# A change to a kernel

A Trainium2 kernel in Tile. Each change is traced through the code before it is run; then its result is given, and at the end why.

## The inputs

From the reference program:

~~~python
D_MODEL = 1024
BATCH = 1
SEQ = 256
DEPTH = 1
N_MEM = 256
D_MIX = D_MODEL
D_MLSTM = D_MIX // 2
N_MLSTM_HEADS = 4
MLSTM_HEAD_DIM = D_MLSTM // N_MLSTM_HEADS
MLSTM_CHUNK = 128
CONV_WIDTH = 5
D_GMLP = D_MIX - D_MLSTM
N_GMLP_GROUPS = 4
GMLP_GROUP_DIM = D_GMLP // N_GMLP_GROUPS
GMLP_CHUNK = 128
N_GATES = 4 * N_MLSTM_HEADS
PROJ_COLS = 4 * D_MLSTM + N_GATES + 2 * D_GMLP
N_XATTN_HEADS = 4
XATTN_HEAD_DIM = D_MODEL // N_XATTN_HEADS
N_EXPERT_GROUPS = 4
EXPERTS_PER_GROUP = 8
N_EXPERTS = N_EXPERT_GROUPS * EXPERTS_PER_GROUP
TOP_K_IN_GROUP = 2
D_EXPERT = D_MODEL // 2
MOE_BLOCK = 128
RMS_EPS = 1e-6
LN_EPS = 1e-5
NEG_INIT = -1e30
DEPTH_2 = 2
N_BRANCHES = 3
NORM_EPS = 1e-6
D_HYENA = 512
HYENA_EMB_DIM = 33
HYENA_FILTER_ORDER = 64
HYENA_FAST_DECAY_PCT = 0.3
HYENA_SLOW_DECAY_PCT = 1.5
HYENA_DECAY_TARGET = 1e-2
GLA_HEADS = 4
GLA_KEY_DIM = 512
GLA_VALUE_DIM = 512
GLA_HEAD_K = GLA_KEY_DIM // GLA_HEADS
GLA_HEAD_V = GLA_VALUE_DIM // GLA_HEADS
GLA_CHUNK = 64
def setup_inputs(seed=0):
    out = dict(first_inputs(seed))
    for name, value in second_inputs(seed + 1).items():
        if name != "x":
            out[name + "_2"] = value
    return out
def setup_inputs(seed=0):
    import zlib
    import numpy as np
    out = dict(_drawn_inputs(seed))
    spreads = {}
    factors = {'conv_b': 4.993, 'b_rg': 8.0, 'ln_v_b': 5.698}
    for name, (base, spread) in spreads.items():
        noise = np.random.default_rng([zlib.crc32(name.encode()), seed]).standard_normal(out[name].shape)
        drawn = base * np.exp(spread * noise) if base else spread * noise
        out[name] = jnp.asarray(drawn.astype(out[name].dtype))
    for name, factor in factors.items():
        out[name] = (out[name] * factor).astype(out[name].dtype)
    return out
~~~

## The kernel

This version passes the check below. Parts that the changes do not touch are left out, as marked.

~~~python
import math
from collections import deque
from contextlib import ExitStack
from functools import partial
from itertools import chain
import numpy as np
import concourse.bass as bass
import concourse.tile as tile
from concourse import mybir
import concourse._compat as _compat
def _quiet(msg, *args, **kwargs):
    return None
# ... lines 13 to 20 left out
OP = mybir.AluOpType
AX = mybir.AxisListType
PSUM = bass.MemoryType.PSUM
P = 128
D = 1024
S = 256
NE = 32
SLOTS = 64
BIG = 10000.0
# ... lines 30 to 32 left out
NF = 22
TWO_PI = (6.28125, float(np.float32(0.0019350051879882812)), float(np.float32(2 * math.pi - 6.28125 - 0.0019350051879882812)))
def _n_chunks(w):
    K, N = w.shape
    a = w.reshape(K // (2 * P), 2, P, N // 512, 512)
    return _pairs(a.transpose(3, 0, 2, 1, 4).reshape(-1, P, 1024))
def _pairs(a):
    n = a.shape[0]
    return np.ascontiguousarray(a.reshape(n // 2, 2, P, 1024).transpose(0, 2, 1, 3)).reshape(n // 2, P, 2048)
def _t_chunks(w):
    K, N = w.shape
    a = w.reshape(K // P, P, N // P, P)
    a = a.transpose(2, 1, 0, 3).reshape(-1, P, K)
    return _pairs(a) if len(a) > 1 else np.ascontiguousarray(a)
def _cols(v):
    return np.ascontiguousarray(v.reshape(-1, P).T)
NB, NH, NL = 6, 5, 4
PLACES = ("kT", "qk", "mTl", "y", "hTh", "hTl", "mTh")
# ... lines 51 to 66 stand in the diff
                     later=s[:, None] > s[None, :]),
    }
    arrays, places = {}, {}
    for name, parts in tables.items():
        parts = {k: np.broadcast_to(np.asarray(v, np.float32), (P, v.shape[1])) for k, v in parts.items()}
        at = np.cumsum([0] + [v.shape[1] for v in parts.values()])
        arrays[name] = np.ascontiguousarray(np.concatenate(list(parts.values()), 1))
        places[name] = {k: (int(n), v.shape[1]) for n, (k, v) in zip(at, parts.items())}
    return arrays, places
_CONST, CST = _constants()
def _tables():
    t, n = np.arange(S), 2 * S
    o = {}
    f = np.arange(S)
# ... lines 81 to 83 left out
    dft = np.concatenate([cos, sin], 1)
    o["dft"] = dft.reshape(2, P, n).transpose(1, 0, 2).reshape(P, -1)
# ... lines 86 to 88 left out
    o["idft"] = inv.reshape(4, P, S).transpose(1, 0, 2).reshape(P, -1)
    band, count = np.zeros((4, S, S)), np.zeros((4, S), np.float32)
    for g, w in enumerate(POOL_WINDOWS):
# ... lines 92 to 97 left out
    o["inv_count"] = (np.float32(1.0) / count).reshape(1, -1)
    o["band"] = band.reshape(4, 2, P, S).transpose(2, 1, 0, 3).reshape(P, -1)
    tp = np.linspace(0.0, 1.0, S, dtype=np.float32)[:, None]
# ... lines 101 to 103 left out
    o["decay"] = np.exp(-tp * np.abs(deltas)).reshape(2, P, 512).transpose(1, 0, 2).reshape(P, -1)
# ... lines 105 to 108 left out
    o["zpos"] = np.concatenate([tp, np.cos(ang), -np.sin(ang)], 1).T
# ... lines 110 to 115 left out
for _n in ("dft", "idft"):
    _hi = _short(_TABLES[_n])
    _TABLES[_n + "_parts"] = np.ascontiguousarray(np.concatenate([_hi, _short(_TABLES[_n] - _hi)], 1))
def _prepare(i):
    o = dict(_CONST)
    o["x"] = i["x"][0].reshape(2, P, D)
    o["mem"] = i["mem"][0].reshape(2, P, D)
    for n in ("g_mix", "g_xattn", "g_mem", "g_moe", "g_head"):
        o[n] = i[n]
    o["ln_v"] = np.concatenate([i["ln_v_g"], i["ln_v_b"]], 1)
# ... lines 126 to 132 left out
    for n, at in enumerate((0, 64, 32, 96)):
        g[:, at:at + 4] = w[:, 2048 + 4 * n:2052 + 4 * n]
        gb[at:at + 4, 0] = i["gate_b"][0, 4 * n:4 * n + 4]
# ... lines 136 to 138 left out
    o["w_gv"] = _n_chunks(w[:, 2576:3088])
    o["conv_w"] = np.ascontiguousarray(i["conv_w"][0, :, 0].reshape(5, 8, P).transpose(2, 1, 0)).reshape(P, 40)
    o["conv_b"] = _cols(i["conv_b"][0])
    o["w_s"] = np.ascontiguousarray(i["w_s"][0].transpose(2, 0, 1)).reshape(P, 512)
    o["b_s"] = np.ascontiguousarray(i["b_s"][0].T)
    o["w_out"] = _n_chunks(i["w_out"][0])
    o["w_q_x"] = _t_chunks(i["w_q_x"][0])
    o["w_k_x"] = _t_chunks(i["w_kv_x"][0][:, :1024])
    o["w_v_x"] = _n_chunks(i["w_kv_x"][0][:, 1024:])
    o["w_o_x"] = _n_chunks(i["w_o_x"][0])
# ... lines 149 to 157 stand in the diff
    o["filt"][:33, :S] = o.pop("zpos")
    o["filt_c"] = np.empty((P, 8), np.float32)
    for l in range(2):
        def p(n):
            return i[n + "_2"][l]
        w = p("w_in")
        o[f"w_hy{l}"] = _t_chunks(w[:, :1536])
        o[f"w_qk{l}"] = _t_chunks(w[:, 1536:2560])
        o[f"w_v{l}"] = _n_chunks(w[:, 2560:3072])
        o[f"w_g{l}"] = _n_chunks(w[:, 3072:3584])
        o[f"w_lr{l}"] = _t_chunks(np.concatenate([w[:, 3584:3616]] * 4, 1))
        o[f"w_pool{l}"] = _n_chunks(w[:, 3616:4128])
        o[f"w_gate{l}"] = _n_chunks(w[:, 4128:])
# ... lines 171 to 173 left out
        for n in ("hy", "ffn"):
            c = p(n + "_conv_w")
            k = c.shape[1] // P
            o[f"{n}_conv_w{l}"] = np.ascontiguousarray(c.reshape(3, k, P).transpose(2, 1, 0)).reshape(P, 3 * k)
            o[f"{n}_conv_b{l}"] = _cols(p(n + "_conv_b"))
        f = o["filt"][:, S + 3 * 64 * l:]
        f[:33, :64], f[:, 64:192] = p("hy_filt_w1"), np.concatenate([p("hy_filt_w2")] * 2, 1)
        o[f"filt_w3{l}"] = np.ascontiguousarray(p("hy_filt_w3").reshape(64, 2, 512).transpose(1, 0, 2)).reshape(P, 512)
        c = np.stack([p("hy_filt_b1"), p("hy_filt_freq1"), p("hy_filt_b2"), p("hy_filt_freq2")], 1)
        o["filt_c"][:, 4 * l:4 * l + 4] = np.concatenate([c] * 2)
        gw = np.zeros((32, 1024), np.float32)
        gw[:16, :512], gw[16:, 512:] = p("gla_gate_w2")
        o[f"gate_w2{l}"] = np.concatenate([gw] * 4)
        o[f"gate_b{l}"] = _cols(p("gla_gate_b").reshape(1024))
        o[f"pool_w{l}"] = np.ascontiguousarray(p("pool_w").transpose(1, 0, 2)).reshape(P, 512)
        o[f"pool_s{l}"] = _cols(p("pool_scale"))
        o[f"w_br{l}"] = np.concatenate([_n_chunks(p("w_br_" + n)) for n in ("pool", "gla", "hyena")])
        o[f"w_out{l}"] = _n_chunks(p("w_out"))
        up = p("ffn_w_up").reshape(D, 2, NF, P).transpose(0, 2, 1, 3).reshape(D, 2 * NF * P)
        o[f"w_up_n{l}"], o[f"w_up{l}"] = _n_chunks(up[:, :512]), _t_chunks(up[:, 512:])
        o[f"w_down{l}"] = _pairs(p("ffn_w_down").reshape(NF, P, D))
    return o
class Kernel:
    def __init__(self, nc, tc, ins, out):
        self.nc, self.tc, self.ins, self.out = nc, tc, ins, out
        self.stream, self.loads, self.splits, self.pos, self.streaming = [], 0, 0, 0, False
# ... lines 200 to 204 left out
    def weights(self, name, n, parts=None):
        if self.streaming:
            self.pos += 1
            self.ahead(min(self.pos - 1 + NH, self.most))
            return self.ready.popleft()
        w = min(1024, self.ins[name].shape[2])
        raw = self.raw(w)
        self.nc.sync.dma_start(raw, self.ins[name][n // 2][:, n % 2 * 1024:][:, :w])
        if self.first_block:
            with self.tc.high_priority(200):
                return self.parts(raw)
        return self.parts(raw, parts)
# ... lines 217 to 222 left out
    def load(self):
        if self.loads < len(self.stream):
            name, n = self.stream[self.loads]
            if name == "w_v0" and n == 0:
                self.gains = [self.bcast(g, pool=self.experts, tag="XT", bufs=6) for g in ("g_final", "norm_mix_pre0")]
# ... lines 228 to 230 left out
            self.raws.append(raw)
            self.nc.sync.dma_start(raw, self.ins[name][n])
            self.loads += 1
    def ahead(self, n):
        while self.splits < min(n, 2 * len(self.stream)):
            raw = self.raws[0]
            self.ready.append(self.parts(raw[:, self.splits % 2 * 1024:][:, :1024]))
            self.splits += 1
            if self.splits % 2 == 0:
                self.raws.popleft()
# ... lines 241 to 252 left out
    def tp(self):
        return self.psum.tile([P, 512], F32, name="tp", tag="tp", bufs=2)
    def misc(self):
        return self.psum.tile([P, 512], F32, name="misc", tag="misc", bufs=2)
    def mm3(self, out, xh, xl, wh, wl, x_stationary, start, stop):
        mm = self.nc.tensor.matmul
        if x_stationary:
            mm(out, xh, wh, start=start, stop=False)
            mm(out, xh, wl, start=False, stop=False)
            mm(out, xl, wh, start=False, stop=stop)
        else:
            mm(out, wh, xh, start=start, stop=False)
            mm(out, wh, xl, start=False, stop=False)
            mm(out, wl, xh, start=False, stop=stop)
# ... lines 267 to 271 left out
    def dense_n(self, xT, name, block, nk, consume, apart=False, held=None, tiles=(0, 1)):
        ps = {t: self.acc() for t in tiles}
        n = nk // 2
        ws = {}
        order = [(h, t) for t in tiles for h in range(n)] if apart else [(h, t) for h in range(n) for t in tiles]
        for h, t in order:
            if h not in ws:
                ws[h] = held[h] if held else self.weights(name, block * n + h)
            wh, wl = ws[h]
            tok = slice(t * P, t * P + P)
            for k in range(2):
                kk = 2 * h + k
                col = slice(k * 512, k * 512 + 512)
                self.mm3(ps[t], xT[0][:, kk, tok], xT[1][:, kk, tok], wh[:, col], wl[:, col], True,
# ... lines 286 to 288 left out
    def dense_t(self, xT, name, chunks, consume):
        hi, lo = xT
        ps = self.acc().rearrange("p (j s) -> p j s", s=S)
        for j, chunk in enumerate(chunks):
            wh, wl = self.weights(name, chunk)
# ... lines 294 to 297 left out
    def bcast(self, name, row=0, n=D, pool=None, tag="gbc", bufs=None):
# ... lines 299 to 349 left out
            xg = self.junk.tile([P, D], F32, name="xn", bufs=2)
# ... lines 351 to 358 left out
    def run(self):
        nc, tc = self.nc, self.tc
        with ExitStack() as ctx:
# ... lines 362 to 379 left out
            with tc.tile_pool(name="b1", bufs=1, reuse_waits="tile") as outer, ExitStack() as moe:
# ... lines 381 to 390 left out
    def block1(self, outer, moe):
        nc, tc = self.nc, self.tc
        mm = nc.tensor.matmul
        x = self.x
        with ExitStack() as ctx:
# ... lines 396 to 404 left out
            self.features(outer.tile([P, 2048], F32, name="features", tag="kT"))
# ... lines 406 to 442 left out
            one = a.tile([P, 1], F32, name="one")
            nc.gpsimd.memset(one, 1.0)
            one = one.to_broadcast([P, S])
# ... lines 446 to 461 left out
            for c in range(4):
                def conv(ps, c=c):
                    for j in range(2):
# ... lines 465 to 467 left out
                        for tap, (o, i) in {0: (slice(2, S), slice(0, S - 2)), 1: (slice(1, S), slice(0, S - 1)),
                                            3: (slice(0, S - 1), slice(1, S)), 4: (slice(0, S - 2), slice(2, S))}.items():
                            nc.vector.scalar_tensor_tensor(y[:, o], ps[:, j, i], cw[:, n, tap:tap + 1], y[:, o],
                                                           op0=OP.mult, op1=OP.add)
                self.dense_t(hT, "w_qk", (2 * c, 2 * c + 1), conv)
            for c in range(2):
                nc.scalar.activation(qk[:, 4 * c:4 * c + 4], qk[:, 4 * c:4 * c + 4], AF.Silu)
# ... lines 475 to 477 left out
            for h in range(4):
                E = a.tile([P, 2, 384], F32, name="E", bufs=2)
                pM = self.misc()
                for d in range(2):
                    r = 32 * d + h
                    mm(pM[:, d * S:(d + 1) * S], self.ident[:, r:r + 1].to_broadcast([P, P]), M, start=True, stop=True)
                for d in range(2):
# ... lines 485 to 490 left out
                    nc.vector.scalar_tensor_tensor(E[:, d, :S], mb, uc[:, whole, 0, r:r + 1], cap,
                                                   op0=OP.add, op1=OP.min)
                    nc.vector.scalar_tensor_tensor(E[:, d, S:], mb[:, th], uc[:, half, 0, r:r + 1], cap[:, dg],
                                                   op0=OP.add, op1=OP.min)
                nc.scalar.activation(E, E, AF.Exp)
                pq = self.misc()
# ... lines 497 to 506 left out
                for t in range(2):
                    pv = self.misc()
# ... lines 509 to 521 left out
                    nc.scalar.activation(hs[:, t, h], f[:, :P], AF.Copy, scale=den[:, 0:1])
                    nc.vector.scalar_tensor_tensor(hs[:, t, h], b[:, :P], den[:, 1:2], hs[:, t, h],
                                                   op0=OP.mult, op1=OP.add)
                    jk = self.junk.tile([P, 512], F32, name="sq")[:, :P]
# ... lines 526 to 536 left out
            ws = a.tile([P, 4, P], F32, name="ws")
            nc.sync.dma_start(ws.rearrange("p a b -> p (a b)"), self.ins["w_s"])
            bs = a.tile([P, 4], F32, name="bs")
            nc.sync.dma_start(bs, self.ins["b_s"])
            def gvn(t, ps):
# ... lines 542 to 547 left out
                nc.vector.tensor_scalar(mv[:, 1:2], mv[:, 1:2], 1e-5, None, op0=OP.add)
# ... lines 549 to 555 left out
            for t in range(2):
                ps = self.misc()
                for g in range(4):
                    mm(ps[:, g * P:(g + 1) * P], ws[:, g], gv[:, t, g * P:(g + 1) * P], start=True, stop=True)
                for g in range(4):
                    gs = slice(g * P, (g + 1) * P)
                    yg = y[:, t, 512 + g * P:512 + (g + 1) * P]
                    nc.vector.scalar_tensor_tensor(yg, ps[:, gs], bs[:, g:g + 1], yg, op0=OP.add, op1=OP.mult)
            nc.vector.tensor_scalar(ss8, ss8, P * EPS, None, op0=OP.add)
# ... lines 565 to 571 left out
            for c in range(4):
                self.dense_t(mT, "w_k_x", (2 * c, 2 * c + 1), lambda ps, c=c: nc.scalar.activation(kT[:, 2 * c:2 * c + 2], ps, AF.Copy))
            yT = tuple(outer.tile([P, 8, S], F32R, name="yT", tag="hT" + n) for n in "hl")
            for t in range(2):
                self.to_T(y[:, t], *yT, t)
            qT_in, fill = self.norm("g_xattn", self.norms, "h")
            def residual(c, then=None):
                def f(t, ps):
                    h = x[:, t, c * 512:(c + 1) * 512]
                    nc.vector.tensor_add(h, ps, h)
                    if then:
                        then(t, x[:, t])
                return f
            self.dense_n(yT, "w_out", 0, 8, residual(0))
            self.dense_n(yT, "w_out", 1, 8, residual(1, fill), True)
# ... lines 587 to 597 stand in the diff
            vx = outer.tile([P, 2, D], F32, name="vx", tag="y")
            def values(c):
                self.dense_n(mT, "w_v_x", c, 8, lambda t, ps: nc.scalar.activation(
                    vx[:, t, c * 512:(c + 1) * 512], ps, AF.Copy))
            values(0)
            self.load()
            qT = outer.tile([P, 8, S], F32, name="qk")
            for c in range(4):
                self.dense_t(qT_in, "w_q_x", (2 * c, 2 * c + 1), lambda ps, c=c: nc.scalar.activation(qT[:, 2 * c:2 * c + 2], ps, AF.Copy))
# ... lines 607 to 610 left out
            for h in range(4):
                pT = a.tile([P, 2, S], F32, name="pT", bufs=4)
                pTs.append(pT)
                for t in range(2):
                    ps = self.misc()
# ... lines 616 to 618 left out
                    nc.vector.tensor_reduce(mx, ps[:, :S], axis=AX.X, op=OP.max)
# ... lines 620 to 625 left out
                    pt = self.tp()
                    for m in range(2):
                        nc.tensor.transpose(pt[:, m * P:(m + 1) * P], p[:, m * P:(m + 1) * P], self.ident)
                    nc.vector.tensor_copy(pT[:, :, t * P:(t + 1) * P], pt[:, :S].rearrange("p (m s) -> p m s", s=P))
# ... lines 630 to 632 left out
            oT = tuple(outer.tile([P, 8, S], F32R, name="oT", tag="hT" + n) for n in "hl")
# ... lines 634 to 647 left out
            hh, hl = (self.norms.tile([P, 2, D], F32R, name="h" + n, tag="h" + n) for n in "hl")
            L, W = (self.const.tile([P, 2, n], F32, name=k) for k, n in (("L", 36), ("W", NE)))
            A = self.const.tile([P, 2, NE], BF16, name="A")
            def logits(t, xt):
                ss = self.squares((xt[:, :512], xt[:, 512:]))
                xg = self.junk.tile([P, D], F32, name="xn", bufs=2)
# ... lines 654 to 657 left out
                ps = self.misc()[:, :36]
                for k in range(8):
                    mm(ps, rT[:, k, t * P:(t + 1) * P], wr[:, k], start=k == 0, stop=k == 7)
                nc.vector.scalar_tensor_tensor(L[:, t], ps, r, br, op0=OP.mult, op1=OP.add)
                normed.append((xg, r))
# ... lines 663 to 665 left out
            for t in range(2):
                self.route(a, L[:, t], A[:, t], W[:, t])
            for t, (xg, r) in enumerate(normed):
                nc.scalar.activation(hh[:, t], xg, AF.Copy, scale=r)
                nc.vector.scalar_tensor_tensor(hl[:, t], xg, r, hh[:, t].bitcast(F32), op0=OP.mult, op1=OP.subtract)
            return hh, hl, A, W
    def moe(self, hh, hl, A, W):
        nc, tc = self.nc, self.tc
        mm = nc.tensor.matmul
        x = self.x
        with ExitStack() as ctx:
            self.streaming = True
            while self.loads < len(self.places):
# ... lines 679 to 686 stand in the diff
            order.enter_context(tc.manual_schedule(engines=engines))
            later = []
            def start(work):
                steps = next(work, 0)
                if steps:
                    later.append((steps, work))
            def go_on():
                works = later[:]
                later.clear()
                for steps, work in works:
                    if steps > 1:
                        later.append((steps - 1, work))
                    else:
                        start(work)
            XT, DT, Dms, G, AT, Y = {}, {}, {}, {}, {}, {}
            def chosen(q):
                Dms[q] = a.tile([P, 2, 4, SLOTS], F32R, name="Dm")
                full = [P, 2, 4, SLOTS]
                nc.vector.tensor_tensor(Dms[q], self.c["slot"][:, None, None, :].to_broadcast(full),
                                        rk[:, :, 4 * q:4 * q + 4, None].to_broadcast(full), op=OP.is_equal)
                XT[q] = []
                yield 1
            def features(q, k):
                if k % 2 == 0:
                    XT[q].append(a.tile([P, 2, 4, 2, SLOTS], F32R, name="XT", bufs=6))
                ps = self.tp()
                for i, h in enumerate((hh, hl)):
                    for t in range(2):
                        mm(ps[:, i * S:(i + 1) * S], h[:, t, k * P:(k + 1) * P],
                           Dms[q][:, t].rearrange("p e j -> p (e j)"), start=t == 0, stop=t == 1)
# ... lines 717 to 861 stand in the diff
            def half(t, n):
                c = slice(n * 512, (n + 1) * 512)
                nc.vector.tensor_add(x[:, t, c], sums[t][n], x[:, t, c])
                squares(t, n, x[:, t, c], 0)
                yield
                nc.vector.scalar_tensor_tensor(ws[t][n], x[:, t, c], 32.0, g[:, c], op0=OP.mult, op1=OP.mult)
                squares(t, n, ws[t][n], 1)
                yield
                if n:
                    r = self.inv_norm(ss[t][0])
                nc.vector.scalar_tensor_tensor(xg[t][:, c], x[:, t, c], D, g2[:, c], op0=OP.mult, op1=OP.mult)
                yield
# ... lines 874 to 876 left out
                nc.vector.tensor_scalar(v, ss[t][1][:, 0:1], ss[t][1][:, 1:2], r, op0=OP.add, op1=OP.mult)
                nc.vector.tensor_scalar(v, v, r, D * EPS, op0=OP.mult, op1=OP.add)
                r2 = self.rsqrt(v)
                yield
                nc.vector.tensor_mul(r2, r, r2)
                fill(t, None, xg[t], r2)
                yield
                for n in range(2):
                    nc.scalar.activation(x[:, t, n * 512:(n + 1) * 512], ws[t][n], AF.Copy, scale=r)
                yield
# ... lines 887 to 893 stand in the diff
                    if step < 2:
                        next(tiles[step])
                    elif step == 3:
                        next(spectra[1])
                    else:
# ... lines 899 to 905 stand in the diff
        cnt = a.tile([P, 2, P], BF16, name="cnt")
# ... lines 907 to 925 stand in the diff
        nc = self.nc
        m, f = (pool.tile([P, 1], F32, name=tag + k, bufs=2) for k in "mf")
        e = pool.tile([P, n], F32, name=tag + "e", bufs=2)
        nc.vector.tensor_reduce(m, v, axis=AX.X, op=OP.max)
        nc.vector.scalar_tensor_tensor(e, v, m, self.c["idx"][:, :n], op0=OP.is_equal, op1=OP.mult)
        nc.vector.tensor_reduce(f, e, axis=AX.X, op=OP.min)
        return m, e, f
    def route(self, pool, L, A, W):
        nc = self.nc
        v = nc.vector
        G, E = 4, NE // 4
        def tile(name, n=1):
            return pool.tile([P, n], F32, name=name, bufs=2)
        gm, e, f = self.first(pool, L[:, :G], G, "rg")
        v.tensor_scalar(e, e, f, -1e30, op0=OP.subtract, op1=OP.mult)
        em = tile("rem", NE)
        v.tensor_tensor(em.rearrange("p (g e) -> p g e", e=E), L[:, G:].rearrange("p (g e) -> p g e", e=E),
                        e[:, :, None].to_broadcast([P, G, E]), op=OP.add)
        m1, e1, f1 = self.first(pool, em, NE, "r1")
        o1 = tile("ro", NE)
        v.tensor_scalar(o1, e1, f1, None, op0=OP.is_equal)
        v.scalar_tensor_tensor(em, o1, -3e38, em, op0=OP.mult, op1=OP.add)
        m2, e2, f2 = self.first(pool, em, NE, "r2")
        v.scalar_tensor_tensor(A, e2, f2, o1, op0=OP.is_equal, op1=OP.add)
        z, top = tile("rz", G), tile("rtop")
        v.tensor_scalar(gm, gm, -1.0, None, op0=OP.mult)
        nc.scalar.activation(z, L[:, :G], AF.Exp, bias=gm, accum_out=top)
        v.tensor_sub(m2, m2, m1)
        nc.scalar.activation(m2, m2, AF.Exp)
        v.tensor_scalar(m1, m2, 1.0, top, op0=OP.add, op1=OP.mult)
        v.reciprocal(m1, m1)
        v.tensor_mul(m2, m2, m1)
        v.tensor_scalar(W, e2, f2, m2, op0=OP.is_equal, op1=OP.mult)
        v.scalar_tensor_tensor(W, o1, m1, W, op0=OP.mult, op1=OP.add)
    def beyond(self, pool, hh, hl, trips, late):
        nc, tc = self.nc, self.tc
        mm = nc.tensor.matmul
        x = self.x
        n = nc.values_load(trips[0:1, 0:1], min_val=0, max_val=NE)
        gu = self.ins["w_egu"].rearrange("(e c) p n -> e c p n", c=4)
        dn = self.ins["w_ed"].rearrange("(e c) p n -> e c p n", c=2)
        with tc.tile_pool(name="beyond", bufs=1, reuse_waits="tile") as b:
            with tc.For_i(0, n, 1) as e:
                wt = b.tile([P, 2, 1], F32, name="wt")
                nc.vector.tensor_copy(wt, late[:, :, bass.ds(e, 1)])
                hT = b.tile([P, 8, S], F32, name="hT")
                for k in range(0, 8, 2):
                    ps = self.tp()
                    for i in range(4):
                        c = slice((k + i // 2) * P, (k + i // 2 + 1) * P)
                        for h in (hh, hl):
                            mm(ps[:, i * P:(i + 1) * P], h[:, i % 2, c].bitcast(F32), self.ident, start=h is hh, stop=h is hl)
                    nc.vector.tensor_copy(hT[:, k:k + 2], ps.rearrange("p (k s) -> p k s", s=S))
                z = b.tile([P, 2, 512], F32, name="zb")
                for i in range(2):
                    ps = [self.acc(), self.acc()]
                    for h in range(2):
                        raw = b.tile([P, 4, 512], F32, name="rawb", bufs=2)
                        nc.sync.dma_start(raw.rearrange("p k n -> p (k n)"),
                                          gu[bass.ds(e, 1), 2 * i + h].rearrange("a p n -> (a p) n"))
# ... lines 986 to 989 left out
                    for t in range(2):
                        if i == 0:
                            nc.scalar.activation(z[:, t], ps[t], AF.Silu)
# ... lines 993 to 995 left out
                for t in range(2):
                    ps = self.tp()
                    for f in range(4):
                        nc.tensor.transpose(ps[:, f * P:(f + 1) * P], z[:, t, f * P:(f + 1) * P], self.ident)
                    nc.vector.tensor_copy(zT[:, :, t * P:(t + 1) * P], ps.rearrange("p (f s) -> p f s", s=P))
                for c in range(2):
                    ps = [self.acc(), self.acc()]
                    raw = b.tile([P, 2048], F32, name="rawb", bufs=2)
                    nc.sync.dma_start(raw, dn[bass.ds(e, 1), c].rearrange("a p n -> (a p) n"))
# ... lines 1005 to 1011 left out
    def sine(self, z, n):
# ... lines 1013 to 1015 left out
        v.tensor_scalar(n, z, 1.0 / (2.0 * math.pi), magic, op0=OP.mult, op1=OP.add)
        v.tensor_scalar(n, n, -magic, -1.0, op0=OP.add, op1=OP.mult)
        for c in TWO_PI:
            v.scalar_tensor_tensor(z, n, c, z, op0=OP.mult, op1=OP.add)
        v.tensor_scalar(z, z, 3.1415925, -3.1415925, op0=OP.min, op1=OP.max)
        nc.scalar.activation(z, z, AF.Sin)
    def features(self, room):
        nc = self.nc
        F = 64
        H = self.hidden
        n, h = room[:, :2 * S].rearrange("p (l s) -> p l s", s=S), room[:F, 2 * S:4 * S].rearrange("p (l s) -> p l s", s=S)
        w = room[:F, 4 * S:4 * S + S + 6 * F]
        nc.sync.dma_start(w, self.ins["filt"])
        c = room[:, 7 * S:7 * S + 8].rearrange("p (l n) -> p l n", l=2)
        nc.sync.dma_start(c.rearrange("p l n -> p (l n)"), self.ins["filt_c"])
        for i in range(2):
            m = (F, P)[i]
            y = H[:, :, 0] if i else h
            ps = self.misc()[:m].rearrange("p (l s) -> p l s", l=2)
            for l in range(2):
                at = S + 3 * F * l
                if i:
                    nc.tensor.matmul(ps[:, l], w[:, at + F:at + 3 * F], h[:, l], start=True, stop=True)
                else:
                    nc.tensor.matmul(ps[:, l], w[:33, at:at + F], w[:33, :S], start=True, stop=True)
            for l in range(2):
                nc.vector.tensor_scalar(y[:, l], ps[:, l], c[:m, l, 2 * i:2 * i + 1], c[:m, l, 2 * i + 1:2 * i + 2],
                                        op0=OP.add, op1=OP.mult)
            self.sine(y, n[:m])
        H = H[F:]
        nc.vector.memset(H[:, :, 0, 0:1], 0.0)
        nc.vector.tensor_scalar(H[:, :, 1], H[:, :, 0], -1.0, None, op0=OP.mult)
        nc.vector.tensor_copy(self.hidden[:F, :, 1], self.hidden[:F, :, 0])
    def filters(self, l, pool):
        nc = self.nc
        mm = nc.tensor.matmul
# ... lines 1052 to 1099 left out
        nc.scalar.activation(y, ps, AF.Identity, bias=b, scale=w[:, 1:2])
        nc.vector.scalar_tensor_tensor(y[:, 1:], ps[:, :S - 1], w[:, 0:1], y[:, 1:], op0=OP.mult, op1=OP.add)
        nc.vector.scalar_tensor_tensor(y[:, :S - 1], ps[:, 1:], w[:, 2:3], y[:, :S - 1], op0=OP.mult, op1=OP.add)
    def post(self, g, t):
# ... lines 1104 to 1113 left out
        def end(then=None):
            r, = rs
            for n in range(2):
                xn = self.x[:, t, n * 512:(n + 1) * 512]
# ... lines 1118 to 1121 left out
    def mix(self, l, hT):
        nc, tc = self.nc, self.tc
        mm = nc.tensor.matmul
        x = self.x
        with ExitStack() as ctx:
# ... lines 1127 to 1135 left out
            up = a.tile([P, 2, 2, 512], F32R, name="up")
# ... lines 1137 to 1312 left out
            Yh, Yl = (a.tile([P, 4, 512], F32R, name="Y", tag=tag) for tag in ("xv", "en"))
            for f in range(2):
# ... lines 1315 to 1319 left out
                Y, u = (self.junk.tile([P, 2, 512], F32, name="Y", tag="xn", bufs=2) for i in range(2))
# ... lines 1321 to 1357 left out
            ws = [self.weights(f"w_out{l}", n) for n in range(4)]
# ... lines 1359 to 1370 left out
            self.up = self.fill.tile([P, 2, 512], F32, name="up")
            self.dense_n(hT, None, 0, 8, lambda t, ps: nc.scalar.activation(self.up[:, t], ps, AF.Copy), True, held)
            return hT
    def ffn(self, l, hT):
        nc, tc = self.nc, self.tc
        x = self.x
        with ExitStack() as ctx:
# ... lines 1378 to 1383 left out
            LEAD = 8
# ... lines 1385 to 1402 left out
            last = NF - LEAD
            ws = {}
            order = [(k, t, n) for k in range(last) for t in range(2) for n in range(2)]
            for k, t, n in order + ([(k, t, n) for t in range(2) for k in range(last, NF) for n in range(2)] if l == 0 else [(k, t, n) for t in range(2) for n in range(2) for k in range(last, NF)]):
                if k not in ws:
                    ws[k] = self.weights(f"w_down{l}", k, k in range(last, NF - 4) and self.room(a, (f"held{k}",)))
                wh, wl = ws[k]
# ... lines 1410 to 1421 left out
def _build(arrays):
    import concourse.bacc as bacc
    nc = bacc.Bacc("TRN2", target_bir_lowering=False, num_devices=1)
    ins = {n: nc.dram_tensor(f"in_{n}", a.shape, F32R if n in SHORT else F32, kind="ExternalInput").ap()
# ... lines 1426 to 1436 left out
~~~

## The check

Each version is built for the chip and then run in the instruction-level simulator with its race detector on. The run must end, and the outputs must be finite and agree with the reference within bounds. A version can fail by a data race, a semaphore race, a deadlock, NaN or inf, wrong values, a read of memory that it has not written, or a refusal by the build. The simulator fills memory that was never written with NaN and refuses most reads of bytes that still belong to an earlier tile. Tile gives a tile its slot at its first write; tiles of one tag take their slots in the order in which the code first writes them, while other ready work may be reordered; a deadlock over slots is found when the kernel is built.

## Change 1, to the kernel above

~~~diff
--- before.py
+++ after.py
@@ -51,16 +51,18 @@
 EARLY = 2
 KEEP = 4
 ORDER = 3,0,0,3,3,0,3,3,0,0,0,3,3,1,0,1,3,1,0,1,1,1,1,1,2,2,1,0
-DOWN = lambda e: () if e in (0, NE - 2) else (e - 1,) if e < NE - 1 else (NE - 3,) if e == NE - 1 else (NE - 2, NE - 1)
-WHEN = dict(features=((1, 1), (1, 4), (1, 5), (1, 7), (3, 5), (3, 6), (3, 7), (4, 0)), chosen=(0, 2),
-            weighted=((1, 8), (1, 9)), filters=(7, 7, 8, 2))
+PAIRS = NE // 2
+MEMBERS = [m * PAIRS + j for j in range(PAIRS) for m in range(2)]
+WHEN = dict(features=((0, 6), (0, 10), (0, 13), (0, 17), (1, 14), (1, 16), (1, 18), (1, 20)), chosen=2,
+            weighted=(11, 19), filters=(8, 15), combine=(3, 5, 7, 9))
+DOWN = lambda j: (j - 1,) if j else ()
 def _constants():
     s, t = np.arange(P), np.arange(S)
     causal = np.where(s[:, None] <= s[None, :], 0.0, -1e30)
     anti = np.where(s[:, None] >= s[None, :], 0.0, -1e30)
     zero = np.zeros((P, P))
     tables = {
-        "cst": dict(ident=np.eye(P), fold=np.concatenate([np.eye(SLOTS)] * 2), slot=np.arange(SLOTS)[None] - BIG,
+        "cst": dict(ident=np.eye(P), fold=np.concatenate([np.eye(SLOTS)] * 2), row=(s % SLOTS)[:, None], slot=np.arange(SLOTS)[None] - BIG,
                     idx=np.arange(NE)[None] - BIG, tri=s[:, None] < s[None, :]),
         "cst1": dict(capf=np.concatenate([causal, zero], 1), capb=np.concatenate([zero, anti], 1)),
         "cst2": dict(fresh_f=(t % GLA_CHUNK != 0)[None], fresh_b=(t % GLA_CHUNK != GLA_CHUNK - 1)[None],
@@ -149,9 +151,9 @@
     r = np.concatenate([i["w_rg"][0], i["w_re"][0]], 1)
     o["w_r"] = np.ascontiguousarray(r.reshape(8, P, 36).transpose(1, 0, 2)).reshape(P, 8 * 36)
     o["b_r"] = np.concatenate([i["b_rg"][0], i["b_re"][0]])[None]
-    gu = np.stack([i["w_gate"][0], i["w_up"][0]], 1).reshape(NE, 2, 4, 2, P, 512)
+    gu = np.stack([i["w_gate"][0], i["w_up"][0]], 1).reshape(NE, 2, 4, 2, P, 512)[MEMBERS]
     o["w_egu"] = _pairs(gu.transpose(0, 1, 2, 4, 3, 5).reshape(NE * 8, P, 1024))
-    dn = i["w_down"][0].reshape(NE, 2, 2, P, 2, 512)
+    dn = i["w_down"][0].reshape(NE, 2, 2, P, 2, 512)[MEMBERS]
     o["w_ed"] = _pairs(dn.transpose(0, 4, 1, 3, 2, 5).reshape(NE * 4, P, 1024))
     o.update({k: v for k, v in _TABLES.items() if k != "idft"})
     o["filt"] = np.zeros((64, S + 2 * 192), np.float32)
@@ -587,11 +589,12 @@
             mix.close()
             early = moe.enter_context(tc.tile_pool(name="early", bufs=1, reuse_waits="tile"))
             self.places = deque([(early, f"early{n}") for n in range(EARLY)] + [(outer, tag) for tag in PLACES])
-            for e in range(NE + 1):
-                if e < NE:
-                    self.stream.extend(("w_egu", 4 * e + n) for n in range(4))
-                for d in DOWN(e):
-                    self.stream.extend(("w_ed", 2 * d + n) for n in range(2))
+            for j in range(PAIRS + 1):
+                if j < PAIRS:
+                    self.stream.extend(("w_egu", 8 * j + 4 * m + 2 * i + n)
+                                       for i in range(2) for m in range(2) for n in range(2))
+                for d in DOWN(j):
+                    self.stream.extend(("w_ed", 4 * d + 2 * m + n) for n in range(2) for m in range(2))
             self.most = 2 * len(self.stream) + 2
             self.stream.extend(("w_v0", n) for n in range(2))
             a = ctx.enter_context(tc.tile_pool(name="xattn", bufs=2, reuse_waits="tile"))
@@ -679,8 +682,13 @@
                 self.load()
             a = ctx.enter_context(tc.tile_pool(name="moe", bufs=1, reuse_waits="tile"))
             rk = a.tile([P, 2, NE], F32, name="rk")
+            mine = a.tile([P, PAIRS], F32, name="mine")
             with tc.tile_pool(name="router", bufs=1, reuse_waits="tile") as b:
-                self.rank(b, hh, hl, A, W, rk)
+                self.rank(b, hh, hl, A, W, rk, mine)
+            rp, wp = (a.tile([P, 2, PAIRS], F32, name=k) for k in ("rp", "wp"))
+            r2 = rk.rearrange("p t (j m) -> p t j m", m=2)
+            nc.vector.tensor_tensor(rp, r2[:, :, :, 0], r2[:, :, :, 1], op=OP.min)
+            nc.vector.tensor_add(wp, W[:, :, :PAIRS], W[:, :, PAIRS:])
             self.experts = a = ctx.enter_context(tc.tile_pool(name="experts", bufs=1, reuse_waits="tile"))
             engines = {mybir.EngineType.PE, mybir.EngineType.Activation, mybir.EngineType.DVE}
             order = ctx.enter_context(ExitStack())
@@ -717,145 +725,152 @@
                 yield 1
                 nc.scalar.activation(XT[q][k // 2][:, k % 2].rearrange("p e i j -> p i e j"),
                                      ps.rearrange("p (i e j) -> p i e j", i=2, j=SLOTS), AF.Copy)
-            def weighted(q, t):
+            def weighted(o, t):
                 if t == 0:
-                    DT[q] = self.junk.tile([P, 4, S], F32, name="DT", tag="xn", bufs=2)
-                twice = [P, 4, 2, SLOTS]
-                Dw = a.tile(twice, F32, name="Dw", bufs=2)
-                nc.vector.tensor_tensor(Dw, Dms[q][:, t, :, None].bitcast(F32).to_broadcast(twice),
-                                        W[:, t, 4 * q:4 * q + 4, None, None].to_broadcast(twice), op=OP.mult)
-                yield 6
-                ps = self.tp()
-                for e in range(4):
-                    nc.tensor.transpose(ps[:, e * P:(e + 1) * P], Dw[:, e].rearrange("p i j -> p (i j)"), self.ident)
+                    DT[o] = self.junk.tile([P, 4, S], F32, name="DT", tag="xn", bufs=2)
+                for h in range(2):
+                    Dw = a.tile([P, 2, 2, SLOTS], F32, name="Dw")
+                    for n in range(2):
+                        j = 4 * o + 2 * h + n
+                        nc.vector.tensor_scalar(Dw[:, n], self.c["slot"][:, None, :].to_broadcast([P, 2, SLOTS]),
+                                                rp[:, t, j:j + 1], wp[:, t, j:j + 1], op0=OP.is_equal, op1=OP.mult)
+                    yield 2
+                    ps = ps if h else self.tp()
+                    for n in range(2):
+                        at = (2 * h + n) * P
+                        nc.tensor.transpose(ps[:, at:at + P], Dw[:, n].rearrange("p i j -> p (i j)"), self.ident)
                 yield 1
-                nc.scalar.activation(DT[q][:, :, t * P:(t + 1) * P], ps.rearrange("p (e s) -> p e s", s=P), AF.Copy)
-            def gate(e, p):
+                nc.scalar.activation(DT[o][:, :, t * P:(t + 1) * P], ps.rearrange("p (n s) -> p n s", s=P), AF.Copy)
+            def gate(j, p):
                 yield 1
                 z = a.tile([SLOTS, 512], F32, name="z")
                 nc.scalar.activation(z, p[SLOTS:], AF.Copy)
                 yield 1
                 nc.vector.tensor_add(z, p[:SLOTS], z)
                 yield 2
-                G[e] = a.tile([P, 512], F32, name="g", bufs=2)
+                G[j] = a.tile([P, 512], F32, name="g")
                 for n in range(2):
-                    nc.scalar.activation(G[e][n * SLOTS:(n + 1) * SLOTS], z, AF.Silu)
-            def gated(e, p):
+                    nc.scalar.activation(G[j][n * SLOTS:(n + 1) * SLOTS], z, AF.Silu)
+            def gated(j, p):
                 yield 1
-                nc.vector.tensor_mul(G[e], G[e], p)
-            def fold(e):
-                g = G.pop(e)
+                nc.vector.tensor_mul(G[j], G[j], p)
+            def fold(j):
+                F = a.tile([P, 2, SLOTS], F32, name="F")
+                nc.vector.tensor_scalar(F[:, 0], self.c["fold"], mine[:, j:j + 1], None, op0=OP.mult)
+                nc.vector.tensor_sub(F[:, 1], self.c["fold"], F[:, 0])
+                yield 2
+                g = G.pop(j)
                 pt = self.tp()
                 for f in range(4):
-                    mm(pt[:, f * SLOTS:(f + 1) * SLOTS], g[:, f * P:(f + 1) * P], self.c["fold"], start=True, stop=True)
+                    mm(pt[:, f * P:(f + 1) * P], g[:, f * P:(f + 1) * P], F.rearrange("p m j -> p (m j)"),
+                       start=True, stop=True)
                 yield 1
-                AT[e] = at = a.tile([P, 4, 2, SLOTS], F32R, name="at", bufs=2)
-                pt = pt[:, :S].rearrange("p (f j) -> p f j", j=SLOTS)
+                AT[j] = a.tile([P, 4, 2, 2, SLOTS], F32R, name="at", bufs=2)
+                at = AT[j].rearrange("p f m i j -> p (f m) i j")
+                pt = pt.rearrange("p (f j) -> p f j", j=SLOTS)
                 nc.scalar.activation(at[:, :, 0], pt, AF.Copy)
                 yield 1
                 nc.vector.tensor_sub(at[:, :, 1], pt, at[:, :, 0].bitcast(F32))
-            def result(e, n, p):
+            def result(j, n, p):
                 yield 1
-                Y[e, n] = a.tile([P, 512], F32, name="ye", bufs=2)
-                nc.scalar.activation(Y[e, n], p, AF.Copy)
+                Y[j, n] = a.tile([P, 512], F32, name="ye", bufs=2)
+                nc.scalar.activation(Y[j, n], p, AF.Copy)
             sums = [[self.acc() for n in range(2)] for t in range(2)]
-            def combine(e, t, n):
-                mm(sums[t][n], DT[e // 4][:, e % 4, t * P:(t + 1) * P], Y[e, n], start=e == 0, stop=e == NE - 1)
+            def combine(j, t, n):
+                mm(sums[t][n], DT[j // 4][:, j % 4, t * P:(t + 1) * P], Y[j, n], start=j == 0, stop=j == PAIRS - 1)
                 yield 1
             def twice(work):
                 n = 1
                 while n:
                     n = next(work)
                     yield n
-            def up(e, plan):
-                q, r = divmod(e, 4)
+            def up(j, plan):
+                q, r = divmod(j, 2)
                 for i in range(2):
                     p = self.misc()
-                    for h in range(4):
+                    for s in range(8):
+                        m, h = divmod(s, 4)
                         go_on()
-                        wh, wl = self.weights("w_egu", 8 * e + 4 * i + h)
+                        wh, wl = self.weights("w_egu", 16 * j + 8 * m + 4 * i + h)
                         for k in range(2):
-                            l = XT[q][h][:, k, r].rearrange("p i j -> p (i j)")
+                            l = XT[q][h][:, k, 2 * r + m].rearrange("p i j -> p (i j)")
                             c = slice(k * 512, k * 512 + 512)
-                            mm(p, l, wh[:, c], start=h == k == 0, stop=False)
-                            mm(p, l, wl[:, c], start=False, stop=h == 3 and k == 1)
-                        for work in plan[4 * i + h]:
+                            mm(p, l, wh[:, c], start=s == k == 0, stop=False)
+                            mm(p, l, wl[:, c], start=False, stop=s == 7 and k == 1)
+                        for work in plan[8 * i + s]:
                             start(work)
-                    start(gated(e, p) if i else gate(e, p))
-            def down(e, plan):
-                at = AT.pop(e)
+                    start(gated(j, p) if i else gate(j, p))
+            def down(j, plan):
+                at = AT.pop(j)
                 for n in range(2):
-                    p = self.tp()
-                    for h in range(2):
+                    p = self.misc()
+                    for s in range(4):
+                        m, h = divmod(s, 2)
                         go_on()
-                        wh, wl = self.weights("w_ed", 4 * e + 2 * n + h)
+                        wh, wl = self.weights("w_ed", 8 * j + 4 * m + 2 * n + h)
                         for k in range(2):
-                            l = at[:, 2 * h + k].rearrange("p i j -> p (i j)")
+                            l = at[:, 2 * h + k, m].rearrange("p i j -> p (i j)")
                             c = slice(k * 512, k * 512 + 512)
-                            mm(p, l, wh[:, c], start=h == k == 0, stop=False)
-                            mm(p, l, wl[:, c], start=False, stop=h == k == 1)
-                        for work in plan[8 + 2 * n + h]:
+                            mm(p, l, wh[:, c], start=s == k == 0, stop=False)
+                            mm(p, l, wl[:, c], start=False, stop=s == 3 and k == 1)
+                        for work in plan[16 + 4 * n + s]:
                             start(work)
-                    start(result(e, n, p))
+                    start(result(j, n, p))
             def flush():
                 while later:
                     go_on()
             spectra = [self.filters(l, a) for l in range(2)]
             next(spectra[0])
             todo = deque(twice(w) for w in spectra[:1] * 12 + spectra[1:] * 12)
-            last = NE // 4 - 1
+            last = PAIRS // 2 - 1
             start(chosen(0))
             for k in range(2):
                 start(features(0, k))
             self.ahead(2)
             go_on()
-            for e in range(NE + 1):
-                q, r = divmod(e, 4)
-                plan = [[] for n in range(12)]
-                if e == 0:
+            for j in range(PAIRS + 1):
+                q, r = divmod(j, 2)
+                plan = [[] for n in range(24)]
+                if j == 0:
                     for k in range(2, 8):
                         plan[k // 2 - 1].append(features(0, k))
+                elif j < PAIRS:
+                    plan[0].append(fold(j - 1))
+                if j == PAIRS - 1:
+                    plan[16].append(fold(j))
+                if j % 4 == 0 and j < PAIRS:
                     for t in range(2):
-                        plan[4].append(weighted(0, t))
-                elif e < NE:
-                    plan[2].append(fold(e - 1))
-                if q <= last:
+                        plan[WHEN["weighted"][t]].append(weighted(j // 4, t))
+                if q < last:
+                    if r == 0:
+                        plan[WHEN["chosen"]].append(chosen(q + 1))
                     for k, (rr, s) in enumerate(WHEN["features"]):
-                        qq = q + 1 - rr // 4
-                        if rr % 4 == r and 0 < qq <= last:
-                            plan[s].append(features(qq, k))
-                    if q < last:
-                        if r == WHEN["chosen"][0]:
-                            plan[7 if e == 0 else WHEN["chosen"][1]].append(chosen(q + 1))
-                        for t in range(2):
-                            if r == WHEN["weighted"][t][0]:
-                                plan[WHEN["weighted"][t][1]].append(weighted(q + 1, t))
-                if 1 < e < NE - 1:
+                        if rr == r:
+                            plan[s].append(features(q + 1, k))
+                if 1 < j < PAIRS:
                     for n in range(2):
                         for t in range(2):
-                            plan[4 + 2 * n + t].append(combine(e - 2, t, n))
-                if e and len(todo) > KEEP:
-                    if len(todo) == 12:
-                        next(spectra[1])
-                    plan[WHEN["filters"][r]].append(todo.popleft())
-                if e < NE:
-                    up(e, plan)
-                for d in DOWN(e):
-                    if e == NE:
-                        plan = [[] for n in range(12)]
-                        for n in range(2):
-                            plan[8 + n].extend(combine(d - 1, t, n) for t in range(2))
-                        if d == NE - 1:
-                            plan[11].extend(combine(d, t, 0) for t in range(2))
-                        if d == NE - 2:
-                            plan[8].append(fold(NE - 1))
+                            plan[WHEN["combine"][2 * n + t]].append(combine(j - 2, t, n))
+                for s in WHEN["filters"]:
+                    if 0 < j < PAIRS and len(todo) > KEEP:
+                        if len(todo) == 12:
+                            next(spectra[1])
+                        plan[s].append(todo.popleft())
+                if j < PAIRS:
+                    up(j, plan)
+                else:
+                    for n in range(2):
+                        plan[17 + n].extend(combine(j - 2, t, n) for t in range(2))
+                    plan[23].extend(combine(j - 1, t, 0) for t in range(2))
+                for d in DOWN(j):
                     down(d, plan)
             g, g2 = self.gains
             nc.vector.tensor_mul(g2, g, g2)
             hT, fill = self.norm("norm_mix_pre0", self.norms, "h", g2)
             ss = [[self.small.tile([P, 2], F32, name="ss") for n in range(2)] for t in range(2)]
             xg = [self.junk.tile([P, D], F32, name="xn", bufs=2) for t in range(2)]
-            ws = [[a.tile([P, 512], F32, name="w", tag=("g", "Dw")[t], bufs=2) for n in range(2)] for t in range(2)]
+            ws = [a.tile([P, 2, 512], F32, name="w", tag="at", bufs=2) for t in range(2)]
+            ws = [[w[:, n] for n in range(2)] for w in ws]
             def squares(t, n, src, to):
                 sq = a.tile([P, 512], F32, name="sq", tag="XT", bufs=6)
                 nc.scalar.activation(sq, src, AF.Square, accum_out=ss[t][to][:, n:n + 1])
@@ -887,7 +902,7 @@
             flush()
             order.close()
             for t in range(2):
-                next(combine(NE - 1, t, 1))
+                next(combine(PAIRS - 1, t, 1))
             with tc.manual_schedule(engines=engines - {mybir.EngineType.PE}):
                 tiles = [chain(half(t, 0), half(t, 1)) for t in range(2)]
                 for step in ORDER:
@@ -899,7 +914,7 @@
                         self.ahead(self.splits + 1)
             self.streaming = False
             return hT
-    def rank(self, a, hh, hl, A, W, rk):
+    def rank(self, a, hh, hl, A, W, rk, mine):
         nc = self.nc
         mm = nc.tensor.matmul
         pr = self.misc()
@@ -907,19 +922,27 @@
         nc.vector.tensor_copy(cnt[:, 0], self.c["tri"])
         nc.vector.memset(cnt[:, 1], 1.0)
         tri, one = cnt[:, 0], cnt[:, 1]
-        mm(pr[:, :NE], tri, A[:, 0], start=True, stop=True)
-        mm(pr[:, NE:2 * NE], one, A[:, 0], start=True, stop=False)
-        mm(pr[:, NE:2 * NE], tri, A[:, 1], start=False, stop=True)
-        mm(pr[:, 2 * NE:3 * NE], one, A[:, 0], start=True, stop=False)
-        mm(pr[:, 2 * NE:3 * NE], one, A[:, 1], start=False, stop=True)
-        nc.vector.scalar_tensor_tensor(rk, A, -BIG, pr[:, :2 * NE].rearrange("p (t e) -> p t e", e=NE),
-                                       op0=OP.mult, op1=OP.add)
+        pr = pr[:, :3 * NE].rearrange("p (t e) -> p t e", e=NE)
+        mm(pr[:, 0], tri, A[:, 0], start=True, stop=False)
+        mm(pr[:, 1], one, A[:, 0], start=False, stop=False)
+        mm(pr[:, 1], tri, A[:, 1], start=False, stop=False)
+        mm(pr[:, 2], one, A[:, 0], start=False, stop=False)
+        mm(pr[:, 2], one, A[:, 1], start=False, stop=False)
+        for t in range(2):
+            mm(pr[:, :, PAIRS:], one, A[:, None, t, :PAIRS].to_broadcast([P, 3, PAIRS]), start=False, stop=t == 1)
+        by_member = lambda v, t: v[:, t].rearrange("p (m j) -> p m j", m=2)
+        by_pair = lambda v, t: v[:, t].rearrange("p (j m) -> p m j", m=2)
+        for t in range(2):
+            nc.vector.scalar_tensor_tensor(by_pair(rk, t), by_member(A, t), -BIG, by_member(pr, t), op0=OP.mult, op1=OP.add)
         most = a.tile([P, 1], F32, name="most")
-        nc.vector.tensor_reduce(most, pr[:, 2 * NE:3 * NE], axis=AX.X, op=OP.max)
+        nc.vector.tensor_reduce(most, pr[:, 2, PAIRS:], axis=AX.X, op=OP.max)
         trips = a.tile([P, 1], I32, name="trips")
         nc.vector.tensor_scalar(trips, most, float(SLOTS), float(NE), op0=OP.is_gt, op1=OP.mult)
+        nc.vector.tensor_scalar(mine, pr[:, 2, :PAIRS], self.c["row"], None, op0=OP.is_gt)
         late = a.tile([P, 2, NE], F32, name="late")
-        nc.vector.scalar_tensor_tensor(late, rk, SLOTS - BIG, W, op0=OP.is_ge, op1=OP.mult)
+        for t in range(2):
+            nc.vector.scalar_tensor_tensor(by_pair(late, t), by_pair(rk, t), SLOTS - BIG, by_member(W, t),
+                                           op0=OP.is_ge, op1=OP.mult)
         self.ahead(2)
         self.beyond(a, hh, hl, trips, late)
     def first(self, pool, v, n, tag):
~~~

### Trace

1. Diff, hunk by hunk.
 - Constants: `PAIRS = 16`, `MEMBERS`, new `WHEN` and `DOWN`, and a constant column `row`.
 - `_prepare`: expert weights reordered by `[MEMBERS]`.
 - Stream: `w_egu` and `w_ed` interleaved by member.
 - `moe` start: new `mine`, `rp`, `wp`.
 - Generators: `weighted`, `fold`, `gate`, `up`, `down`, `combine` now work on pairs; `Dw`, `F`, `g` have one buffer; `down` takes `misc` instead of `tp`.
 - Main loop: `plan` has 24 places, over `range(PAIRS + 1)`.
 - Tail: `ws` uses tag `at`.
 - `rank`: one PSUM accumulation, pair-ordered `rk` and `late`, and `mine`.

2. Does the weight order match? `MEMBERS` puts expert 16m+j at index 2j+m. Loads for gate/up are at `8 * j + 4 * m + 2 * i + n`, which is 4(2j+m)+2i+n. `up` consumes i, then m, then h, the stream's own order. `w_ed` at `4 * d + 2 * m + n` is 2(2d+m)+n, consumed n, m, h. Total pairs stay 16·8+16·4 = 192. This agrees.

3. Rank in PSUM. `mm(pr[:, 0], tri, A[:, 0], start=True...)` clears the written bits of the whole bank. `pr[:, 1]` and `pr[:, 2]` first land on clear bits, so they overwrite, then accumulate. The Trainium skill's PSUM page gives this as a working idiom for disjoint columns of one bank. The last two products add member 0's total to columns 16..31 of all three blocks, whose bits are set. Member 1's ranks therefore follow member 0's, and `pr[:, 2, PAIRS:]` is the pair total. `stop` has no effect on the data.

4. Can one token occupy both members? Routing picks two experts in a single group of 8, while j and j+16 lie two groups apart. So `min` of the two `rk` entries is the chosen one (about −10000 against a nonnegative value), and `wp` adds a zero. `by_pair(rk, t)` puts (m, j) at 2j+m, and `Dms[q]` takes 4q..4q+3, so `2 * r + m` selects pair 2q+r. Overflow goes to `late`, also in pair order, as `beyond` and the reordered weights expect.

5. `fold`: `F[:, 0]` keeps rows where the member-0 count exceeds the slot row, and `F[:, 1]` keeps the rest. Four blocks of 128 columns fill one 512-column bank. `AT` is [P,4,2,2,64], and `at[:, 2 * h + k, m]` gives [P,2,64], 128 stationary columns. The shapes agree.

6. Which plan places are executed? `up` runs `for work in plan[8 * i + s]` with i in 0..1 and s in 0..7, places 0..15. `down` runs `plan[16 + 4 * n + s]`, places 16..23, and only inside `for d in DOWN(j)`. With `DOWN = lambda j: (j - 1,) if j else ()`, `DOWN(0)` is empty. `plan` is rebuilt at the head of each trip, so nothing carries over.

7. Trip j=0: q=0, r=0, last=7. Prologue features(0,0..1) run, and (0,2..7) go to places 0, 1, 2. `chosen(1)` is at place 2. With r=0 the pairs in `WHEN["features"]` are (0,6), (0,10), (0,13), (0,17), so features(1,0), (1,1), (1,2) run at 6, 10, 13. features(1,3) is put at place 17. That place is never visited.

8. The same trip puts `weighted(0, 0)` at 11 and `weighted(0, 1)` at `WHEN["weighted"][1]` = 19. Place 19 is also never visited. Is either recovered by another line? At j=1, r=1 supplies only k=4..7. `weighted` is next planned at j=4 with o=1. The `if j == 0` branch adds only features(0,k). `flush()` runs only what `start` had put in `later`. No printed line starts the two lost works.

9. Consequence for XT. features(1,2) appends the tile `XT[1][1]` and writes index 0 of its second dimension. features(1,3) was to write `XT[1][1][:, 1]`. The later k=4 and k=6 append the next tiles, so list positions stay right and no KeyError arises. Trip j=2 has q=1, r=0; in `up(2)`, s=1 gives h=1, and k=1 reads `XT[q][h][:, k, 2 * r + m]` = `XT[1][1][:, 1, 0]`. Half of that tile (2·4·2·64 floats, 4096 bytes per partition in all, 2048 of them here) has no writer. This is the sixth XT tile, in a slot that no earlier XT tile used, since four went to q=0 and one to `XT[1][0]`.

10. Consequence for DT. `DT[0]` is [P,4,256]; only columns 0..127 of each pair are copied. In j=2, place 5 starts `combine(0, 1, 0)`, reading `DT[0][:, 0, 128:256]`, unwritten too. It comes after the read in step 9 on the PE, whose order in code is fixed by the manual schedule.

11. Could a slot deadlock come earlier? `misc` for j=1: i=0 reuses up(0)'s first tile, read by `gate(0)` before that; i=1 reuses the second, read by `gated(0)` at the first `go_on` of j=1. `g`: `fold(j-1)` reads it at step 2, and `gate(j)` writes it near step 11. The seventh XT tile comes at j=1 place 14, after `XT[0][0]` is last read at s=4 of i=1, place 12. `Dw` is rewritten after its transposes. `tp`: `fold` holds one over steps 2..4, and `weighted(0,0)` one over 13..16 beside one features tile. The `filters` generator's tiles are in omitted lines and are not judged.

12. Middle trip j=4: places 17 and 19 lie in down(3) and do run. Last trip j=16: `down(15)` finds `AT[15]`, made by `fold(15)` from place 16 of j=15; combines at 17, 18, 23 follow their results. Only j=0 loses work.

13. Forecast: the ranking and pairing arithmetic is sound, but two scheduled works of j=0 fall into places that no loop visits. Because this is plain Python control flow, the loss holds on every schedule. The first fault expected is the matmul in `up(2)` reading the unwritten half of `XT[1][1]`, followed by the unwritten half of `DT[0]`. NaN in the output would be a later effect of the same read.

Verdict before the run: it reads memory that it has not written, or goes out of bounds (chance of passing: 3 in 100).

### Result

The version read memory that it had not written, or went out of bounds.

~~~text
RuntimeError: Attempt to read data for sbuf tensor XT_2975 (id: 471) accessed memory that's potentially conflicting with
  - gv_939 (line 536, 
~~~

## Trying a fix

Steps 7 to 9 find this fault: trip 0 loses `features(1, 3)` at place 17, and `XT_2975` is likely the half-written `XT[1][1]`, whose bytes the message says belonged to `gv_939`. Its line 536 is the older tile's, and the message is cut. Step 8's `weighted(0, 1)` needs the same cure.

~~~diff
--- before.py
+++ after.py
@@ -857,4 +857,7 @@
                             next(spectra[1])
                         plan[s].append(todo.popleft())
+                if j == 0:
+                    for s in range(16, 24):
+                        plan[15].extend(plan[s])
                 if j < PAIRS:
                     up(j, plan)
~~~

Both lost works now start at place 15 of trip 0, behind the second `Dw` transposes of `weighted(0, 0)`. `features(1, 3)` makes two live `tp` tiles; both are copied at the next `go_on`. `weighted(0, 1)` takes `tp` at step 1 of trip 1, `fold(0)` at step 2: again two, and `DT[0]` is complete before trip 2. The remaining risk is a hidden fault in the left-out `filters` or tail lines, which trip 0's repair does not touch. Chance of passing: 82 in 100.

The patched version passed the check.

The pass confirms that the two dropped works were the fault: trip 0 now starts both, so the patch cures it, and keeps the pairing whole. It gives up only their spacing in that trip, since both share place 15 with nothing moved elsewhere. Trip 16 skips places 0 to 15, but the guards put no work there. No run tested either moved work alone, and the patched version was not run on a chip.

## Why change 1 failed

The rule that decides comes from the code: work in a place that its trip does not visit is dropped, because `plan` is rebuilt in the next trip. In the old kernel all the work of e=0 lay in the places 0 to 7, which `up` visits: `plan[4]` for weighted (later groups used 8 and 9, in `down`), place 7 for chosen, and no features of the next group in that trip. On a chip the code would feed leftover bytes into the expert products on every schedule.

The trace in hindsight. Steps 6 to 9 decided it, and they hold. The failing run settles that an XT read is refused first. The loss in `DT[0]` of steps 8 and 10 was never reached by that run; the code shows it, and the patched version starts that work too. Step 11 left the `filters` tiles, in omitted lines, unjudged; the pass shows no fault there. The patched version keeps the ranking, fold and stream order unchanged, so its pass supports steps 2 to 5, in the simulator only.

To carry over. When a change puts work into numbered places of a software-pipelined loop, list for the first and last trips which places are really visited, and match every planned work against that list. A place served only by a stage that a trip skips loses that trip's work silently.
